# A change to a kernel

A Trainium2 kernel in raw Bass. Each change is traced through the code before it is run; then its result is given, and at the end why.

## The inputs

From the reference program:

~~~python
D_MODEL = 1024
BATCH = 1
SEQ = 512
DEPTH = 1
N_GROUPS = 4
GROUP_WIDTH = D_MODEL // N_GROUPS
HEAD_DIM = 64
GROUP_HEADS = GROUP_WIDTH // HEAD_DIM
CONV_CH = GROUP_WIDTH
CONV_WIDTH = 3
NSA_HEADS = GROUP_HEADS
CMP_LEN = 32
CMP_STRIDE = 16
SLC_LEN = 64
N_SLC = 16
WINDOW = 512
CMP_HIDDEN = GROUP_WIDTH
MLA_HEADS = GROUP_HEADS
Q_LORA = 3 * GROUP_WIDTH // 4
KV_LORA = GROUP_WIDTH // 2
NOPE_DIM = HEAD_DIM
ROPE_DIM = HEAD_DIM // 2
V_DIM = HEAD_DIM
ROPE_THETA = 10000.0
SB_HEADS = GROUP_HEADS
N_BUCKETS = 32
MAX_DISTANCE = 128
D_FF = 4 * D_MODEL
Q_BLOCK = 128
EPS = 1e-6
A_SIZES = [CONV_CH] * 3
NSA_SIZES = [NSA_HEADS * HEAD_DIM] + [HEAD_DIM] * 6 + [3 * NSA_HEADS]
MLA_SIZES = [Q_LORA, KV_LORA, ROPE_DIM]
SB_SIZES = [SB_HEADS * HEAD_DIM] * 3
IN_SIZES = A_SIZES + NSA_SIZES + MLA_SIZES + SB_SIZES
IN_COLS = sum(IN_SIZES)
f32 = jnp.float32
RET_HEADS = 4
RET_DK = 128
RET_DV = 256
RET_CHUNK = 128
GLA_HEADS = 4
GLA_DK = 128
GLA_DV = 256
GLA_RANK = 16
def setup_inputs(seed=0):
    out = dict(first_inputs(seed))
    for name, value in second_inputs(seed + 1).items():
        if name != "x":
            out[name + "_2"] = value
    return out
def setup_inputs(seed=0):
    import zlib
    import numpy as np
    out = dict(_drawn_inputs(seed))
    spreads = {}
    factors = {'conv_b': 3.803,
     'nsa_q_norm': 7.627,
     'nsa_k_norm': 7.966,
     'mla_q_a_norm': 5.567,
     'mla_kv_norm': 3.912,
     'mla_q_norm': 6.123,
     'mla_k_norm': 5.59,
     'norm2_w': 2.71,
     'ret_norm_w_2': 28.0,
     'ret_norm_b_2': 64.0,
     'gla_b_alpha_2': 13.322,
     'gla_norm_w_2': 27.656,
     'attn_sinks_2': 45.512,
     'rel_bias': 3.444,
     'out_norm_w': 3.502,
     'norm_mix_pre_2': 4.314,
     'norm_mix_post_2': 8.0,
     'norm_ffn_pre_2': 7.184,
     'norm_ffn_post_2': 8.0}
    for name, (base, spread) in spreads.items():
        noise = np.random.default_rng([zlib.crc32(name.encode()), seed]).standard_normal(out[name].shape)
        drawn = base * np.exp(spread * noise) if base else spread * noise
        out[name] = __import__('jax').numpy.asarray(drawn.astype(out[name].dtype))
    for name, factor in factors.items():
        out[name] = (out[name] * factor).astype(out[name].dtype)
    return out
~~~

## The kernel

This version passes the check below. Parts that the changes do not touch are left out, as marked.

~~~python
from contextlib import ExitStack
import numpy as np
import concourse.bass as bass
from concourse import mybir
ALU = mybir.AluOpType
ACT = mybir.ActivationFunctionType
F32 = mybir.dt.float32
F32R = mybir.dt.float32r
AX = mybir.AxisListType.X
P = 128
T = 512
NT = T // P
D = 1024
KD = D // P
# ... lines 15 to 18 left out
N_CMP = (T - CMP_LEN) // CMP_STRIDE + 1
NH = 4
HD = 64
# ... lines 22 to 25 left out
F2 = 2816 // P
HALF2 = F2 // 2
GC = 64
# ... lines 29 to 36 stand in the diff
    for name, n in (("norm1", 8), ("conv_w", 6), ("conv_b", 2), ("nsa_q", 1), ("nsa_k", 2), ("mla_qa", 2),
                    ("mla_kv", 1), ("mla_q", 1), ("mla_k", 1), ("out_norm", 8), ("norm2", 8), ("pos", 32),
                    ("pre", 8), ("post", 8), ("ret_w", 8), ("ret_b", 8), ("b_alpha", 4), ("gla_w", 8),
                    ("fpre", 8), ("fpost", 8), ("sinks", 16), ("head_of", 4)):
# ... lines 41 to 45 left out
def plan():
    order, slots = [], {}
# ... lines 48 to 50 left out
    def fm(name, src="h"):
        lin(name, "fm", 1, src)
    def together(names, src="h"):
        first = len(order)
        for name in names:
            fm(name, src)
        ends = order[first:]
        del order[first:]
        return (lambda k0, k1: ("fmk", tuple(names), src, k0, k1)), ends
    def quarters(name, src="h"):
# ... lines 61 to 68 left out
    def tm(name, ns, cols):
        return [lambda s=s: lin((name, "s", s), "tm", 1, name, cols, s, ns) for s in range(ns)]
    def sqs(key, n):
        return [("sq", key, c) for c in range(n)]
# ... lines 73 to 81 left out
        for i, step in enumerate(main):
# ... lines 83 to 86 left out
        for step in filler[n:]:
# ... lines 88 to 93 left out
    def F(name, src="h"):
        return lambda: fm(name, src)
    def run(steps):
        for step in steps:
            put(step)
# ... lines 99 to 106 left out
    part, ends = together(("kvc", "ksw"))
# ... lines 108 to 148 left out
    part, ends = together([("wout", c) for c in range(3)])
# ... lines 150 to 156 left out
    part, ends = together([("up1", 0, c) for c in range(3)])
    run([part(0, KD)] + ends)
    for half in range(2):
# ... lines 160 to 171 left out
    part, ends = together([("rq", 0), ("rk", 0), ("rq", 1)])
# ... lines 173 to 197 left out
    run([F(("wk", c)) for c in range(2)] + tm("wv", 2, 256))
    filler = branch(1, whole=quarters)[4:]
    for c, at in ((1, 0), (2, 3), (3, 5), (4, 8), (5, 10), (6, 13), (7, 15)):
        filler[4 * at:4 * at] = quarters(("wq", c))
    weave(attention([tuple(("swa", c, hf, qt) for hf in range(2)) for c in range(8) for qt in range(NT)]), filler)
    run(branch(2, [("swa_split", 0)]))
# ... lines 204 to 222 stand in the diff
N_SLOTS = sum(n for _, n in SLOTS.values())
WHOLE = [SLOTS[s[1]][0] for s in ORDER if s[0] == "cmp_up"]
# ... lines 225 to 238 stand in the diff
    def __init__(self, known):
        self.known = known
# ... lines 241 to 243 left out
    def did(self, name, *key, by=1):
        self.n[name] = self.n.get(name, 0) + by
        assert (name, key) not in self.at, (name, key)
        self.at[(name, key)] = self.n[name]
        return self.sem[name], by
    def after(self, name, *key):
        v = self.at.get((name, key)) or self.known.get((name, key))
        assert v or not self.known, (name, key)
        return self.sem[name], v or 1
# ... lines 253 to 256 left out
def _program(ctx, nc, a, known):
    C = Counts(known)
    did, after = C.did, C.after
# ... lines 260 to 270 left out
    def sb(name, shape, dt=F32):
        return ctx.enter_context(nc.sbuf_tensor(name, shape, dt))
    bank = [ctx.enter_context(nc.psum_tensor(f"bank{b}", [P, 512], F32)) for b in range(8)]
    x_sb = sb("x_sb", [P, KD, T])
    h_hi, h_lo = sb("h_hi", [P, KD, T], F32R), sb("h_lo", [P, KD, T], F32R)
# ... lines 276 to 278 left out
    ones = sb("ones", [P, P])
    ident = sb("ident", [P, P])
    sq = sb("sq", [P, 2, T])
    sq_sum = sb("sq_sum", [P, T])
    rstd_t = sb("rstd_t", [P, 3, T])
    tmp = sb("tmp", [P, 2, T])
    att_l = sb("att_l_t", [P, 4, T])
# ... lines 286 to 289 left out
    r_h = sb("r_h", [P, T])
    area = ExitStack()
    def sa(name, shape, dt=F32):
        return area.enter_context(nc.sbuf_tensor(name, shape, dt))
# ... lines 294 to 306 left out
    part = ExitStack()
    def sp_(name, shape, dt=F32):
        return part.enter_context(nc.sbuf_tensor(name, shape, dt))
# ... lines 310 to 317 left out
    def sm_(name, shape, dt=F32):
        return mla_first.enter_context(nc.sbuf_tensor(name, shape, dt))
# ... lines 320 to 330 left out
    def sn(name, shape, dt=F32):
        return nsa.enter_context(nc.sbuf_tensor(name, shape, dt))
# ... lines 333 to 342 left out
    cmp_s = sn("cmp_s_t", [P, 4, NT, NH])
# ... lines 344 to 354 left out
    merged = sa("merged_t", [P, KD, T])
# ... lines 356 to 359 left out
    def si(name, shape, dt=F32):
        return inner.enter_context(nc.sbuf_tensor(name, shape, dt))
# ... lines 362 to 366 left out
    def sg(name, shape, dt=F32):
        return fp.enter_context(nc.sbuf_tensor(name, shape, dt))
# ... lines 369 to 385 left out
    wv = si("wv", [P, NT, 256])
    alibi = si("alibi", [P, 16, 256])
    swa_o = wq
    inner.close()
    m_hl = [si("m_hi", [P, KD, T], F32R), si("m_lo", [P, KD, T], F32R)]
    inner.close()
# ... lines 392 to 398 stand in the diff
    def col(name, c=0, n=1, parts=P):
        return par[0:parts, PCOL[name] + c:PCOL[name] + c + n]
    tenants = {}
    n_tenants = [0] * 8
    def full(name):
        b, k = tenants[name]
        return C.sem[f"bank_full{b}"], k + 1
    def evacuated(name):
        b, k = tenants[name]
        return C.sem[f"bank_free{b}"], k + 1
    def release(name):
        return C.sem[f"bank_free{tenants[name][0]}"], 1
    def ps(name):
        return bank[tenants[name][0]]
    slot_done = {}
    def ev(name):
        return ("bank", name)
    norms = {
        "n1": ([x_sb[:, c] for c in range(KD)], P, T, ones, 1 / D, "eps", [("x", c // 2) for c in range(KD)]),
        "n2": ([x_sb[:, c] for c in range(KD)], P, T, ones, 1 / D, "eps", [ev(("wout", c)) for c in range(KD)]),
        "pre": ([x_sb[:, c] for c in range(KD)], P, T, ones, 1 / D, "eps",
                [ev(("down1", 1, c)) for c in range(KD)]),
# ... lines 421 to 427 stand in the diff
        "nq0": ([nq[:, 0]], P, T, ones64, 1.0, "eps*64", [ev("nq0")]),
        "nq1": ([nq[:, 1]], P, T, ones64, 1.0, "eps*64", [ev("nq1")]),
        "kcmp": ([cmp_k[:, 0, 0:N_CMP]], P, N_CMP, ones64, 1 / HD, "eps", [ev("cmp_k")]),
        "cq": ([cq[:, c] for c in range(2)], P, T, ones, 1 / 192, "eps", [ev("cq0"), ev("cqr")]),
        "ckv": ([ckv[:]], P, T, ones, 1 / P, "eps", [ev("ckv")]),
# ... lines 433 to 440 left out
    for g in range(4):
        srcs = ([ev(("ab", c)) for c in range(2)] if g == 0 else
# ... lines 443 to 447 left out
    for step in ORDER:
# ... lines 449 to 453 left out
    sq_use = {}
    for step in ORDER:
        if step[0] == "sq":
            sq_use[step[1:]] = len(sq_use)
    sq_uses = list(sq_use)
    def rstd(key):
        _, parts, cols, *_ = norms[key]
# ... lines 461 to 466 stand in the diff
        elif w[0] == "ev":
            eng.wait_ge(*after(w[1], *w[2:]))
        else:
            eng.wait_ge(C.sem[f"x_in{w[1]}"], 16)
# ... lines 471 to 492 left out
        _, c, hf, qt = u
# ... lines 494 to 509 left out
    SB_OFF = [0, 512, 896, 1152]
# ... lines 511 to 513 left out
    def _(pe):
        filled = list(range(8))
        def take(name):
            b = filled.pop(0)
            if n_tenants[b]:
                pe.wait_ge(C.sem[f"bank_free{b}"], n_tenants[b])
            tenants[name] = (b, n_tenants[b])
            n_tenants[b] += 1
            return bank[b]
        def fill(name, ins, keep=False):
            b = tenants[name][0]
            ins.then_inc(C.sem[f"bank_full{b}"], 1)
            if not keep:
                filled.append(b)
# ... lines 528 to 533 left out
        def mm(out, lhs, rhs, start, stop, **kw):
            return pe.matmul(out, lhs, rhs, start=start, stop=stop, **kw)
# ... lines 536 to 541 left out
        def slot_free(i, ins=None, name=None):
            if name is not None:
                slot_done[i] = full(name)
            else:
                ins.then_inc(*did("slot_used", i))
# ... lines 547 to 554 stand in the diff
                rhs = sq[0:parts, sq_use[(key, 0)] % 2, 0:cols]
            elif n_src == KD:
                pe.wait_ge(*after("sq_v", key, KD - 2))
                mm(out[:], one[:], sq_sum[:], True, False)
                pe.wait_ge(*after("sq_s", key, KD - 1))
                fill(("ms", key), mm(out[:], one[:], sq[:, sq_use[(key, KD - 1)] % 2], False, True))
# ... lines 561 to 571 left out
        seen_h, chunks_seen = "n1", set()
        for step in ORDER:
            stage = step[0]
            if stage == "bias_tables":
                pe.wait_ge(C.sem["misc_in"], 16 * N_MISC)
                pe.wait_ge(*after("bcast_v"))
# ... lines 578 to 580 left out
            elif stage == "norm":
                ms(step[1], len(norms[step[1]][0]))
            elif stage == "r_cols":
                key = step[1]
                pe.wait_ge(*after("rstd", key))
                out = take(("r_cols", key))
                for t in range(NT):
# ... lines 588 to 604 stand in the diff
            elif stage == "fmk":
                _, names, src, k0, k1 = step
                for name in names:
                    if k0 == 0:
                        slot_ready(SLOTS[name][0])
                        take(name)
                xh, xl = lin_src[src]
                blocks = [(k, name) for k in range(k0, min(k1, KD - 2)) for name in names]
                blocks += [(k, name) for name in names for k in range(max(k0, KD - 2), k1)]
                for k, name in blocks:
                    i = SLOTS[name][0]
# ... lines 616 to 622 stand in the diff
                        last = mm(ps(name)[:], wh, xl[:, k], False, k == KD - 1)
                    else:
                        x_chunk_ready(src, name, k)
                        last = mm3(ps(name)[:], wh, wl, xh[:, k], xl[:, k], k == 0, k == KD - 1)
                    if k == KD - 1:
                        fill(name, last)
# ... lines 629 to 642 left out
            elif stage == "tm":
                _, slot, name, cols, s, ns = step
# ... lines 645 to 925 left out
    def _(act):
# ... lines 927 to 935 left out
        def chain(ins):
            ins.then_inc(C.sem["s_chain"], 1)
            C.n["s_chain"] = C.n.get("s_chain", 0) + 1
            act.wait_ge(C.sem["s_chain"], C.n["s_chain"])
        def copy_out(name, dst, src_ap, scale=1.0):
            act.wait_ge(*full(name))
            act.activation(dst, src_ap, ACT.Copy, scale=scale).then_inc(*release(name))
        def sq_free(key, c):
# ... lines 944 to 960 stand in the diff
            functions("exp_ln")
            act.wait_ge(*full(("ms", key)))
# ... lines 963 to 965 left out
            if key == "n1":
                act.wait_ge(*after("table", "eps"))
            e = EPS_COL[eps]
            act.activation(rstd(key), ps(("ms", key))[0:parts, 0:cols], ACT.Ln, scale=scale,
                           bias=epst[0:parts, e:e + 1]).then_inc(*release(("ms", key)))
            act.wait_ge(*evacuated(("ms", key)))
            act.activation(rstd(key), rstd(key), ACT.Exp, scale=-0.5).then_inc(*did("rstd", key))
# ... lines 973 to 978 left out
        for step in ORDER:
# ... lines 980 to 987 left out
                for h in range(NH):
                    copy_out(("toep", h), toep[:, h], ps(("toep", h))[:])
# ... lines 990 to 999 stand in the diff
                square(*step[1:])
            elif stage == "fm":
# ... lines 1002 to 1032 left out
                elif key == "up1":
                    _, half, c = name
                    n = half * HALF1 + c
                    act.wait_ge(*full(name))
                    if n == 0:
                        act.wait_ge(*after("h_ready", "n2", KD - 1))
                    if n >= 2:
                        act.wait_ge(*after("hid", "down1", (n - 2) // HALF1, (n - 2) % HALF1))
                    act.activation(r1[:, n % 2], ps(name)[:], ACT.Relu).then_inc(*release(name))
                    act.wait_ge(*evacuated(name))
                    act.activation(r1[:, n % 2], r1[:, n % 2], ACT.Square).then_inc(*did("hid_s", name))
# ... lines 1044 to 1052 left out
                elif key in ("rg", "gg"):
# ... lines 1054 to 1059 left out
                    act.activation(sig[:, n % 2], ps(name)[:], ACT.Sigmoid).then_inc(*did("gate_s", name))
# ... lines 1061 to 1063 left out
                elif key == "gate":
# ... lines 1065 to 1069 left out
                    act.activation(sig[:, n % 2], ps(name)[:], ACT.Sigmoid).then_inc(*release(name))
# ... lines 1071 to 1074 left out
                elif name == "kvc":
                    act.wait_ge(*evacuated(name))
                    act.dma_start(kv_raw[HD:P, 0, 0:T - 1], kv_raw[0:HD, 0, 1:T]).then_inc(C.sem["kv_in"], 16)
                    act.dma_start(kv_raw[0:HD, 1], att_l[HD:P, 0]).then_inc(C.sem["kv_in"], 16)
                elif key == "wk":
                    if name[1] == 0:
                        act.wait_ge(*after("o_ready", 1, KD - 1))
                    copy_out(name, wk[:, name[1]], ps(name)[:])
# ... lines 1083 to 1096 stand in the diff
                    continue
                if name == ("rv", 0):
                    act.wait_ge(*full(("down1", 1, KD - 1)))
# ... lines 1100 to 1102 left out
                for t in range(NT):
                    if name == "v1":
                        if t == 0:
                            act.wait_ge(*evacuated(("r_cols", "n1")))
# ... lines 1107 to 1111 left out
                if name == "v1":
                    act.wait_ge(*evacuated(("v1", NT - 1)))
                    act.activation(gates[:], v1[:, :, 384:396], ACT.Exp, scale=-1.0).then_inc(*did("cmp_s", "g"))
            elif stage == "cmp_down":
                copy_out("cmp_k", cmp_k[:, 0, 0:N_CMP], ps("cmp_k")[:, 0:N_CMP])
            elif stage == "cmp_up":
# ... lines 1118 to 1122 left out
                act.activation(cmp_t[rows], ps(("cmp_u", kv))[rows, 0:256], ACT.Exp,
                               scale=-1.0).then_inc(*did("cmp_s", kv))
# ... lines 1125 to 1135 left out
            elif stage == "cmp_scores":
                act.wait_ge(*after("cmp_v", "l"))
                act.activation(cmp_p[:, :, :, 0:N_CMP], cmp_p[:, :, :, 0:N_CMP], ACT.Exp).then_inc(*did("cmp_s", "exp"))
# ... lines 1139 to 1197 left out
            elif stage == "x_again":
                act.wait_ge(*full(("nsa_o", 1) if step[1] == 0 else ("r", NH - 1, 0)))
                cc = slice(4 * step[1], 4 * step[1] + 4)
                act.dma_start(x_sb[:, cc], a["x"][:, cc]).then_inc(C.sem["x_back"], 16)
# ... lines 1202 to 1233 left out
    def _(dve):
        def chain(ins):
            ins.then_inc(C.sem["v_chain"], 1)
            C.n["v_chain"] = C.n.get("v_chain", 0) + 1
            dve.wait_ge(C.sem["v_chain"], C.n["v_chain"])
        def own(name, *key):
            dve.wait_ge(*after(name, *key))
        def split(t, hi, lo, *event):
            chain(dve.tensor_copy(hi, t))
            dve.tensor_tensor(lo, t, hi.bitcast(F32), ALU.subtract).then_inc(*did(*event))
# ... lines 1244 to 1255 stand in the diff
                    own("sq_v", key, c - 1)
                dve.tensor_tensor(sq_sum[0:parts, 0:cols], b[0] if c == 1 else sq_sum[0:parts, 0:cols], b[1],
                                  ALU.add).then_inc(*did("sq_v", key, c))
        def scaled(key, dst, src, w, parts=P):
            return dve.scalar_tensor_tensor(out=dst, in0=src, scalar=w, in1=rstd(key), op0=ALU.mult, op1=ALU.mult)
        for i, v in enumerate(EPS_VAL):
            ins = dve.memset(epst[:, i:i + 1], v)
        ins.then_inc(*did("table", "eps"))
        dve.memset(ones[:], 1.0).then_inc(*did("ones_set"))
# ... lines 1265 to 1268 left out
        dve.memset(rb[N_BUCKETS:N_BUCKETS + 1, :], NEG).then_inc(*did("bcast_v"))
        last_h = None
        for step in ORDER:
            stage = step[0]
            if stage == "bias_tables":
                dve.memset(y[:, 5:8], 0.0).then_inc(*did("zeros"))
                for n, (c0, w) in enumerate(TAB):
                    dve.wait_ge(*full(("tab", n)))
                    dve.tensor_copy(tab[:, c0:c0 + w], ps(("tab", n))[0:NH, 0:w]).then_inc(*release(("tab", n)))
            elif stage == "sq":
# ... lines 1279 to 1285 stand in the diff
            elif stage == "r_cols":
                key = step[1]
                dve.wait_ge(*full(("r_cols", key)))
                dve.tensor_copy(r_col[:, 0:NT], ps(("r_cols", key))[:, 0:NT]).then_inc(*release(("r_cols", key)))
            elif stage in ("apply_h", "y_out"):
                key = step[1] if stage == "apply_h" else "y"
                if last_h is not None:
                    dve.wait_ge(*full(last_h))
                chunks = range(KD) if stage == "apply_h" else (2 * step[1], 2 * step[1] + 1)
# ... lines 1295 to 1302 stand in the diff
                    scaled(nk, tmp[:, c % 2], src, w).then_inc(*did(*event))
                    return event
                own("rstd", nk)
                event = normed(chunks[0])
                for c in chunks:
                    t = tmp[:, c % 2]
                    own(*event)
                    dve.tensor_copy(h_hi[:, c], t).then_inc(*did("h_hi", key, c))
# ... lines 1311 to 1313 left out
                    dve.tensor_tensor(h_lo[:, c], t, h_hi[:, c].bitcast(F32), ALU.subtract)\
                       .then_inc(*did("h_ready", key, c))
                own("h_ready", key, chunks[-1])
            elif stage == "fm":
# ... lines 1318 to 1321 left out
                if name == "kvc":
# ... lines 1323 to 1326 left out
                    dve.tensor_tensor(att_l[HD:P, 0], ps(name)[HD:P, :], r_h[HD:P], ALU.mult).then_inc(*release(name))
                    dve.wait_ge(*evacuated(name))
                elif name in ("ksw", "nq0", "nq1", "cq0", "ckv", "sk0", "sk1"):
# ... lines 1330 to 1332 left out
                    dve.tensor_tensor(dst, ps(name)[:], r_h[:], ALU.mult).then_inc(*release(name))
                    dve.wait_ge(*evacuated(name))
                elif name in ("sq0", "sq1"):
                    dve.wait_ge(*full(name))
                    dve.scalar_tensor_tensor(out=s_qk[:, int(name[2])], in0=ps(name)[:], scalar=HD ** -0.5, in1=r_h[:],
                                             op0=ALU.mult, op1=ALU.mult).then_inc(*release(name))
                    dve.wait_ge(*evacuated(name))
                elif name == "cqr":
# ... lines 1341 to 1343 left out
                    dve.tensor_tensor(kr[HD:QKD, 0], ps(name)[HD:QKD, :], r_h[HD:QKD], ALU.mult).then_inc(*release(name))
                    dve.wait_ge(*evacuated(name))
                elif key in ("ac", "au", "ab"):
# ... lines 1347 to 1349 left out
                    if key == "ac":
                        if c == 0:
                            chain(dve.memset(conv_t[:], 0.0))
                        ins = dve.tensor_tensor(conv_t[:, 1, 2:2 + T], ps(name)[:], r_h[:], ALU.mult)
                    elif key == "au":
                        ins = dve.tensor_tensor(v, ps(name)[:], conv_t[:, 1, 2:2 + T], ALU.mult)
                    else:
                        own("conv_y", c)
                        ins = dve.tensor_tensor(y[:, c], ps(name)[:], conv_t[:, 1, 2:2 + T], ALU.mult)
                    ins.then_inc(*release(name))
                    dve.wait_ge(*evacuated(name))
                elif key == "wout":
# ... lines 1362 to 1364 left out
                    dve.wait_ge(*full(name))
                    dve.tensor_tensor(x_sb[:, c], ps(name)[:], x_sb[:, c], ALU.add).then_inc(*release(name))
# ... lines 1367 to 1372 stand in the diff
                    own("hid_s", name)
                    if half == 1 and c == 0:
                        dve.wait_ge(*full(("down1", 0, KD - 1)))
                    if half == 0 and c == 0:
                        dve.wait_ge(*full(("wout", KD - 1)))
                    split(r1[:, (half * HALF1 + c) % 2], hid1[0][:, c], hid1[1][:, c], "hid", "down1", half, c)
                elif key in ("rg", "gg"):
# ... lines 1380 to 1382 left out
                    dve.tensor_tensor(silu[:, e], ps(name)[:], sig[:, n % 2], ALU.mult).then_inc(*release(name))
                    dve.wait_ge(*evacuated(name))
                elif key == "br":
# ... lines 1386 to 1389 left out
                    t = merged[:, m] if b == 0 else tmp[:, n % 2]
                    ins = dve.tensor_tensor(t, ps(name)[:], sig[:, n % 2], ALU.mult)
                    ins.then_inc(*release(name))
                    dve.wait_ge(*evacuated(name))
                    if b:
# ... lines 1395 to 1400 stand in the diff
                    own("gate_s", ("fg", half, c))
# ... lines 1402 to 1409 stand in the diff
                    dve.wait_ge(*evacuated(name))
                    split(t, hid2[0][:, c], hid2[1][:, c], "hid", "down2", half, c)
            elif stage == "tm" and step[4] < step[5] - 1:
                continue
            elif stage == "tm" and step[2] == "v1":
# ... lines 1415 to 1417 left out
                dve.reciprocal(gates[:], gates[:]).then_inc(*did("gate_v"))
# ... lines 1419 to 1421 left out
            elif stage == "down":
# ... lines 1423 to 1425 left out
                if name[0] == "down1" or name[1] == 1:
# ... lines 1427 to 1429 left out
                    dve.tensor_tensor(dst, ps(nm)[:], dst, ALU.add).then_inc(*release(nm))
                else:
                    dve.tensor_copy(f_acc[:, o], ps(nm)[:]).then_inc(*release(nm))
            elif stage == "cmp_x":
# ... lines 1434 to 1438 left out
                cols = slice(512 * kv, 512 * kv + 512)
                t = cmp_x[:, cols].rearrange("p (j n) -> p j n", n=32)
                chain(dve.memset(cmp_x[:, cols], 0.0))
                for half in range(2):
                    ins = dve.tensor_tensor(t[:, 8 * half:8 * half + 8, 0:N_CMP],
                                            v4[:, :, 0, half:half + N_CMP],
                                            pos[:, 8 * half:8 * half + 8, None].to_broadcast([P, 8, N_CMP]), ALU.add)
                ins.then_inc(*did("cmpx", kv))
                own("cmpx", kv)
            elif stage == "nsa_apply" and step[1] == "ksw":
                own("rstd", "ksw")
                rs = rstd("ksw")
                for dst, p0 in ((kw_d, HD), (ks_d, 0)):
                    ins = dve.scalar_tensor_tensor(out=dst[p0:p0 + HD], in0=ks_d[p0:p0 + HD], scalar=col("nsa_k", 1)[p0:p0 + HD],
# ... lines 1453 to 1512 left out
                dve.tensor_tensor(p3, p3, bc(0), ALU.subtract).then_inc(*did("cmp_v", "l"))
# ... lines 1514 to 1519 left out
                dve.tensor_tensor(p3, p3, bc(3), ALU.mult).then_inc(*did("cmp_v", "p"))
# ... lines 1521 to 1543 left out
                        dve.tensor_scalar(sm[:, 1:2], sm[:, 0:1], -1.0, None, ALU.mult).then_inc(*did("att_n", u))
# ... lines 1545 to 1558 left out
                        dve.tensor_scalar(L, L, sm[:, 3:4], None, ALU.mult).then_inc(*did("att_p", u))
# ... lines 1560 to 1564 left out
            elif stage == "mla_lora":
                own("rstd", "cq")
                for c in range(2):
                    ins = scaled("cq", cq[:, c], cq[:, c], col("mla_qa", c))
# ... lines 1569 to 1599 left out
            elif stage == "sb_scores":
                _, pair, kt = step
                w = T - kt * P
                for h in (2 * pair, 2 * pair + 1):
# ... lines 1604 to 1607 left out
                    sp = sb_sp[:, h % 2, SB_OFF[kt]:SB_OFF[kt] + w]
# ... lines 1609 to 1637 left out
            elif stage in ("ret_out", "gla_out"):
# ... lines 1639 to 1644 left out
                for e in range(2):
# ... lines 1646 to 1648 left out
                    ins = scaled(key, t, src, col("ret_w" if ret else "gla_w", c))
                    ins.then_inc(*did("ret_done" if ret else "gla_done", h, e))
                    own("ret_done" if ret else "gla_done", h, e)
                    if ret:
                        ins = dve.scalar_tensor_tensor(out=t, in0=t, scalar=col("ret_b", c), in1=silu[:, e],
                                                       op0=ALU.add, op1=ALU.mult)
                    else:
                        ins = dve.tensor_tensor(t, t, silu[:, e], ALU.mult)
# ... lines 1657 to 1662 left out
            elif stage == "gla_decay":
# ... lines 1664 to 1667 left out
                dve.tensor_scalar(g_eb, ps(("gz", h))[:], col("b_alpha", h), 0.0, ALU.add, ALU.min)\
                   .then_inc(*release(("gz", h)))
# ... lines 1670 to 1690 left out
            elif stage == "gla_turn":
                h = step[1]
                dve.wait_ge(*full(("ga_s", h)))
                dve.tensor_tensor(ga_m, ps(("ga_s", h))[:].rearrange("p (m i) -> p m i", m=NT),
                                  gmask[:, None, :].to_broadcast([P, NT, P]), ALU.mult).then_inc(*release(("ga_s", h)))
            elif stage == "gla_chunks":
                h = step[1]
                for n in range(NGC - 1):
                    dve.wait_ge(*full(("kv", h, n)))
                    src = ps(("kv", h, n))[:, 0:256]
                    if n == 0:
                        ins = dve.tensor_copy(g_st[:, 0], src)
                    else:
                        dve.wait_ge(*evacuated(("kv", h, n - 1)))
                        a_n = g_eb[:, (n + 1) * GC - 1:(n + 1) * GC]
# ... lines 1706 to 1739 stand in the diff
            w = [col("conv_w", 2 * k + c) for k in range(3)]
            pool.tensor_tensor(v, v, r_h[:], ALU.mult).then_inc(*did("p_conv", c, 0))
            pool.wait_ge(*after("p_conv", c, 0))
            pool.tensor_scalar(yc, v, w[2], col("conv_b", c), ALU.mult, ALU.add).then_inc(*did("p_conv", c, 1))
            for k in (1, 0):
                pool.tensor_scalar(t, conv_t[:, 0, k:k + T], w[k], None, ALU.mult).then_inc(*did("p_conv", c, 2, k))
                pool.wait_ge(*after("p_conv", c, 2, k))
                pool.tensor_tensor(yc, yc, t, ALU.add).then_inc(*did("p_conv", c, 3, k))
# ... lines 1748 to 1755 stand in the diff
            if n >= SPL:
                pool.wait_ge(*slot_done[SPLIT[n - SPL]])
            hi, lo, raw = w_hi[:, RING[i]], w_lo[:, RING[i]], w_raw[:, n % RAW]
# ... lines 1759 to 1765 stand in the diff
            sp.dma_start(w_raw[:, i], a["w"][i]).then_inc(C.sem[f"w_landed{i}"], 16)
        for g in range(4):
            sp.dma_start(x_sb[:, 2 * g:2 * g + 2], a["x"][:, 2 * g:2 * g + 2]).then_inc(C.sem[f"x_in{g}"], 16)
        for step in ORDER:
            stage = step[0]
            name = step[1]
            if stage in ("fm", "tm", "cmp_up") or (stage == "down" and step[3] == 0):
                first, count = SLOTS[name]
                for i in range(first, first + count):
                    if i in WHOLE:
                        u = WHOLE.index(i)
                        if u >= NW:
                            sp.wait_ge(*slot_done[WHOLE[u - NW]])
                        sp.dma_start(u_raw[u % NW], a["w"][i]).then_inc(C.sem[f"u_landed{u % NW}"], 16)
                        continue
                    n = SPLIT.index(i)
                    if n >= RAW:
                        sp.wait_ge(*after("w_lo", SPLIT[n - RAW]))
                    if n >= FIRST_LOADS:
                        sp.dma_start(w_raw[:, n % RAW], a["w"][i]).then_inc(C.sem[f"w_landed{n % RAW}"], 16)
            if name == (("rv", 0), "s", 0):
                sp.wait_ge(*full(("down1", 1, KD - 1)))
                sp.dma_start(decay[:], a["decay"]).then_inc(C.sem["late_in"], 16)
            if name == ("br", 0, 2):
                sp.wait_ge(*after("o_ready", 0, KD - 1))
                sp.wait_ge(C.sem["late_in"], 16)
                for t, src in ((wa2, "wa2"), (gscan, "gscan"), (gmask, "gmask")):
                    sp.dma_start(t[:], a[src]).then_inc(C.sem["late_in"], 16)
                sp.wait_ge(C.sem["late_in"], 16 * 4)
            if stage == "tm" and name == ("wv", "s", 1):
                sp.wait_ge(*full(("gla_o", 3, 1)))
                sp.wait_ge(*after("o_ready", 1, KD - 1))
# ... lines 1798 to 1805 stand in the diff
N_CONST = 1
N_MISC = 2
# ... lines 1808 to 1853 left out
def _weights(v):
# ... lines 1855 to 1857 left out
    ab, ac, au, nq, kc, vc, ks, vs, kw, vw, ng, cq, ckv, kr, sq, sk, sv = [
# ... lines 1859 to 1873 left out
    for half in range(2):
# ... lines 1875 to 1881 left out
    rq, rk, rv, rg, gq, gk, gv, gg, ga, sq, sk, sv, gate = [w2[:, at[i]:at[i + 1]] for i in range(len(sizes))]
# ... lines 1883 to 1893 left out
    sq = sq.reshape(D, 16, HD)[:, pairs].reshape(D, 1024)
# ... lines 1895 to 1909 left out
    for half in range(2):
# ... lines 1911 to 1920 left out
def _params(v):
    f = v["x"].dtype
    cols = lambda w: np.pad(w, (0, -len(w) % P)).reshape(-1, P).T
    twice = lambda w: np.concatenate([w, w])[:, None]
    pos = v["cmp_pos"][0].reshape(2, 16, P)
    parts = [cols(v["norm1_w"][0]),
# ... lines 1927 to 1936 left out
    return np.ascontiguousarray(np.concatenate(parts, axis=1).astype(f))
# ... lines 1938 to 1971 left out
~~~

## The check

Each version is built for the chip and then run in the instruction-level simulator with its race detector on. The run must end, and the outputs must be finite and agree with the reference within bounds. A version can fail by a data race, a semaphore race, a deadlock, NaN or inf, wrong values, a read of memory that it has not written, or a refusal by the build. The simulator fills memory that was never written with NaN and refuses most reads of bytes that still belong to an earlier tile. The race detector takes semaphore waits and drains, with what follows from them, as order. Queue order serves between TensorE's matmuls and transposes, except in the row-tile case below; on another engine it does not order a compute instruction's write after an earlier compute instruction's read, whatever the distance. It also counts as data races, when nothing orders them, two engines on one PSUM bank and 32-partition quadrant, reads included; two matmuls from different row tiles of one tiling mode into one bank and quadrant; and two Pool instructions in which different Q7 cores both read or both write the same 16 partitions, the cores being counted from each operand's start partition. A wait on an engine's compute instruction covers its earlier compute instructions. Most reads of SBUF or PSUM bytes last written under another tensor's name are refused, padding included.

## Change 1, to the kernel above

~~~diff
--- before.py
+++ after.py
@@ -29,8 +29,6 @@
 NGC = T // GC
 RAW = 3
 SPL = 3
-POOLED = (4, 7)
-POOLED_ORDER = (0, 1, 2, 4, 3, 5, 7, 6)
 PCOL = {}
 def _columns():
     at = 0
@@ -204,19 +202,18 @@
     for c in range(KD):
         run([F(("wout2", c), "m"), ("sq", "post", c)])
     order.append(("norm", "post"))
-    for c in POOLED_ORDER:
-        run([("residual", "post", c), ("sq", "fpre", c)])
-    order.append(("norm", "fpre"))
-    order.append(("apply_h", "fpre", "fpre"))
+    for c in range(KD):
+        run([("residual", "post", c), ("u", "fpre", c)])
     part, ends = together([("fg", 0, 0), ("fu", 0, 0), ("fg", 0, 1)])
-    run([part(0, KD)] + ends + [F(("fu", 0, 1))])
+    alone, end = together([("fu", 0, 1)])
+    run([part(0, KD)] + sqs("fpre", KD) + [alone(0, KD), ("norm", "fpre")] + ends + end)
     for half in range(2):
         for c in range(2 * (half == 0), HALF2):
             fm(("fg", half, c))
             fm(("fu", half, c))
         down(("down2", half), HALF2, "fpost")
     order.append(("norm", "fpost"))
-    for c in POOLED_ORDER:
+    for c in range(KD):
         order.append(("residual", "fpost", c))
     return order, slots
 ORDER, SLOTS = plan()
@@ -225,14 +222,13 @@
 SPLIT = [i for i in range(N_SLOTS) if i not in WHOLE]
 RING = {i: n % SPL for n, i in enumerate(SPLIT)}
 NW = 3
-UNNORMED = ("n1",)
+UNNORMED = ("n1", "fpre")
 FIRST_LOADS = 2
 TOGETHER = {name for step in ORDER if step[0] == "fmk" for name in step[1]}
-PE_SUM = ("fpre",)
-U_WEIGHT = {"n1": "norm1"}
+U_WEIGHT = {"n1": "norm1", "fpre": "fpre"}
 SEMAPHORES = """x_in0 x_in1 x_in2 x_in3 x_back ones_set r_cols mask_in mixer_in kv_in ksw_in kr_in zeros table_out sq_pe const_in wqb_in misc_in late_in bias_in y_out
 w_hi w_lo slot_used v_chain s_chain sq_s sq_v rstd rstd_used ms_lo
-h_t h_hi h_ready x_pool p_chain bias_v bcast_v gate_v nsa_v cmpx cmp_s cmp_v att_l att_n att_exp att_p att_tr att_done
+h_t h_hi u_hi h_ready x_pool p_chain bias_v bcast_v gate_v nsa_v cmpx cmp_s cmp_v att_l att_n att_exp att_p att_tr att_done
 lora mla_k mla_q mla_rot sb_sp sb_exp sb_a sb_pe conv_y y_ready p_conv hid_s hid x_ready ret_s ret_a ret_d ret_done sil
 o_ready m_ready gla_v gla_s gla_kd gla_st gla_a gla_done prod gate_s merged merged_hl q_s swa_s ft lo_t table""".split()
 class Counts:
@@ -392,7 +388,7 @@
     mixers.close()
     f_acc = merged
     hid2 = [si("hid2_hi", [P, HALF2, T], F32R), si("hid2_lo", [P, HALF2, T], F32R)]
-    sig2 = si("sig2", [P, 2, T])
+    sig2, sig_g = si("sig2", [P, 2, T]), si("sig_g", [P, 2, T])
     inner.close()
     area.close()
     lin_src = {"h": (h_hi, h_lo), "o": o_hl, "m": m_hl}
@@ -421,7 +417,7 @@
         "post": ([merged[:, c] for c in range(KD)], P, T, ones, 1 / D, "eps",
                  [ev(("wout2", c)) for c in range(KD)]),
         "fpre": ([x_sb[:, c] for c in range(KD)], P, T, ones, 1 / D, "eps",
-                 [("ev", "x_pool" if c in POOLED else "x_ready", "post", c) for c in range(KD)]),
+                 [("ev", "x_ready", "post", c) for c in range(KD)]),
         "fpost": ([f_acc[:, c] for c in range(KD)], P, T, ones, 1 / D, "eps",
                   [ev(("down2", 1, c)) for c in range(KD)]),
         "ksw": ([ks_d], P, T, ones64, 1 / HD, "eps", [ev("ksw")]),
@@ -461,6 +457,15 @@
         if key in UNNORMED:
             return r_h[0:parts, 0:cols]
         return rstd_t[0:parts, ring_at[key] % 3, 0:cols]
+    def h_free(eng, key):
+        last = None
+        for step in ORDER[:ORDER.index(("u", key, 0))]:
+            if step[0] == "fm" and step[2] == "h":
+                last = step[1]
+            elif step[0] == "tm":
+                last = (step[2], NT - 1)
+        if last is not None:
+            eng.wait_ge(*full(last))
     def wait_src(eng, w):
         if w[0] == "bank":
             eng.wait_ge(*evacuated(w[1]))
@@ -547,8 +552,6 @@
                 slot_done[i] = after("slot_used", i)
         def ms(key, n_src):
             srcs, parts, cols, one, *_ = norms[key]
-            if key in PE_SUM:
-                return
             out = take(("ms", key))
             if n_src == 1:
                 pe.wait_ge(*after("sq_s", key, 0))
@@ -588,17 +591,7 @@
                     last = mm(out[:, t:t + 1], r_h[0:1, t * P:(t + 1) * P], ones[0:1, 0:1], True, True,
                               skip_group_check=True)
                 fill(("r_cols", key), last)
-            elif stage == "sq" and step[1] in PE_SUM:
-                _, key, c = step
-                first, final = c == POOLED_ORDER[0], c == POOLED_ORDER[-1]
-                out = take(("ms", key)) if first else ps(("ms", key))
-                pe.wait_ge(*after("sq_s", key, c))
-                ins = mm(out[:], ones[:], sq[:, sq_use[(key, c)] % 2], first, final)
-                if final:
-                    fill(("ms", key), ins)
-                else:
-                    ins.then_inc(*did("sq_pe", key, c))
-            elif stage == "apply_h":
+            elif stage in ("apply_h", "u"):
                 seen_h = step[1]
             elif stage == "y_out":
                 seen_h = "y"
@@ -616,7 +609,7 @@
                     wsl = slice(k * P, (k + 1) * P)
                     wh, wl = w_hi[:, RING[i], wsl], w_lo[:, RING[i], wsl]
                     if src == "h" and ("h_ready", seen_h, k) not in chunks_seen:
-                        pe.wait_ge(*after("h_hi", seen_h, k))
+                        pe.wait_ge(*after("u_hi" if seen_h in UNNORMED else "h_hi", seen_h, k))
                         mm(ps(name)[:], wh, xh[:, k], k == 0, False)
                         mm(ps(name)[:], wl, xh[:, k], False, False)
                         x_chunk_ready(src, name, k)
@@ -944,17 +937,20 @@
             u = sq_use[(key, c)]
             if u >= 2:
                 k2, c2 = sq_uses[u - 2]
-                if len(norms[k2][0]) == 1 or c2 == (POOLED_ORDER[-1] if k2 in PE_SUM else KD - 1):
+                if len(norms[k2][0]) == 1 or c2 == KD - 1:
                     act.wait_ge(*full(("ms", k2)))
-                elif k2 in PE_SUM:
-                    act.wait_ge(*after("sq_pe", k2, c2))
                 else:
                     act.wait_ge(*after("sq_v", k2, max(c2, 1)))
         def square(key, c):
             srcs, parts, cols, one, scale, eps, waits = norms[key]
-            wait_src(act, waits[c])
+            src = srcs[c]
+            if (key, c) == ("post", KD - 1):
+                act.wait_ge(*full(("wout2", c)))
+                src = ps(("wout2", c))[:]
+            else:
+                wait_src(act, waits[c])
             sq_free(key, c)
-            act.activation(sq[0:parts, sq_use[(key, c)] % 2, 0:cols], srcs[c], ACT.Square)\
+            act.activation(sq[0:parts, sq_use[(key, c)] % 2, 0:cols], src, ACT.Square)\
                .then_inc(*did("sq_s", key, c))
         def norm(key):
             srcs, parts, cols, one, scale, eps, waits = norms[key]
@@ -990,10 +986,12 @@
             elif stage == "u":
                 _, key, c = step
                 srcs, waits = norms[key][0], norms[key][6]
+                if c == 0:
+                    h_free(act, key)
                 wait_src(act, waits[c])
                 act.activation(h_hi[:, c], srcs[c], ACT.Copy, scale=col(U_WEIGHT[key], c))\
-                   .then_inc(*did("h_hi", key, c))
-                if c == KD - 1:
+                   .then_inc(*did("u_hi", key, c))
+                if (key, c) == ("n1", KD - 1):
                     act.dma_start(onehot[:], a["onehot"]).then_inc(C.sem["misc_in"], 16)
                     act.dma_start(rb[0:N_BUCKETS, :], a["rel_bias"]).then_inc(C.sem["misc_in"], 16)
             elif stage == "sq":
@@ -1083,14 +1081,11 @@
                 elif key == "fg":
                     _, half, c = name
                     n = half * HALF2 + c
-                    act.wait_ge(*full(name))
-                    if n == 0:
-                        act.wait_ge(*full(("swa_o", 7)))
-                        act.wait_ge(*after("h_ready", "fpre", KD - 1))
+                    act.wait_ge(*evacuated(name))
                     if n >= 2:
                         act.wait_ge(*evacuated(("fu", (n - 2) // HALF2, (n - 2) % HALF2)))
                     functions("sigmoid")
-                    act.activation(sig2[:, n % 2], ps(name)[:], ACT.Sigmoid).then_inc(*did("gate_s", name))
+                    act.activation(sig_g[:, n % 2], sig2[:, n % 2], ACT.Sigmoid).then_inc(*did("gate_s", name))
             elif stage == "tm":
                 _, _, name, _, s, ns = step
                 if s < ns - 1:
@@ -1244,12 +1239,12 @@
             own(*event)
         def squares(key, c):
             srcs, parts, cols, *_ = norms[key]
-            if 0 < c < KD - 1 and key not in PE_SUM:
+            if 0 < c < KD - 1:
                 own("sq_s", key, c)
                 b = [sq[0:parts, sq_use[(key, x)] % 2, 0:cols] for x in (c - 1, c)]
                 if c == 1:
                     for k2 in reversed(norm_order[:norm_at[key]]):
-                        if len(norms[k2][0]) > 1 and k2 not in PE_SUM:
+                        if len(norms[k2][0]) > 1:
                             dve.wait_ge(*full(("ms", k2)))
                             break
                 else:
@@ -1279,7 +1274,10 @@
                 squares(*step[1:])
             elif stage == "u":
                 _, key, c = step
-                own("h_hi", key, c)
+                if c == 0:
+                    h_free(dve, key)
+                wait_src(dve, norms[key][6][c])
+                own("u_hi", key, c)
                 dve.scalar_tensor_tensor(out=h_lo[:, c], in0=norms[key][0][c], scalar=col(U_WEIGHT[key], c),
                                          in1=h_hi[:, c].bitcast(F32), op0=ALU.mult, op1=ALU.subtract)\
                    .then_inc(*did("h_ready", key, c))
@@ -1295,8 +1293,6 @@
                 nk = step[1] if stage == "apply_h" else ("y", step[1])
                 def normed(c):
                     src, w = (y[:, c], col("out_norm", c)) if key == "y" else (x_sb[:, c], col(step[2], c))
-                    if key == "fpre" and c in POOLED:
-                        dve.wait_ge(*after("x_pool", "post", c))
                     if c - 2 >= chunks[0]:
                         own("h_ready", key, c - 2)
                     event = ("rstd_used", nk) if c == chunks[-1] else ("h_t", key, c)
@@ -1367,6 +1363,8 @@
                 elif key == "wout2":
                     c = name[1]
                     dve.wait_ge(*full(name))
+                    if c == KD - 1:
+                        own("sq_s", "post", c)
                     dve.tensor_copy(merged[:, c], ps(name)[:]).then_inc(*release(name))
                 elif key == "up1":
                     _, half, c = name
@@ -1395,6 +1393,14 @@
                         chain(dve.tensor_tensor(merged[:, m], merged[:, m], t, ALU.add))
                     if b == 2:
                         split(merged[:, m], m_hl[0][:, m], m_hl[1][:, m], "m_ready", m)
+                elif key == "fg":
+                    _, half, c = name
+                    n = half * HALF2 + c
+                    if n == 0:
+                        own("rstd", "fpre")
+                    dve.wait_ge(*full(name))
+                    dve.tensor_tensor(sig2[:, n % 2], ps(name)[:], r_h[:], ALU.mult).then_inc(*release(name))
+                    dve.wait_ge(*evacuated(name))
                 elif key == "fu":
                     _, half, c = name
                     n = half * HALF2 + c
@@ -1402,8 +1408,8 @@
                     if half == 1 and c == 0:
                         dve.wait_ge(*full(("down2", 0, KD - 1)))
                     s = sig2[:, n % 2]
-                    dve.tensor_tensor(s, ps(("fg", half, c))[:], s, ALU.mult).then_inc(*release(("fg", half, c)))
-                    dve.wait_ge(*evacuated(("fg", half, c)))
+                    chain(dve.tensor_tensor(s, s, sig_g[:, n % 2], ALU.mult))
+                    chain(dve.tensor_tensor(s, s, r_h[:], ALU.mult))
                     dve.wait_ge(*full(name))
                     t = tmp[:, n % 2]
                     dve.tensor_tensor(t, ps(name)[:], s, ALU.mult).then_inc(*release(name))
@@ -1706,34 +1712,23 @@
                         ins = dve.scalar_tensor_tensor(out=g_st[:, n], in0=g_st[:, n - 1], scalar=a_n, in1=src,
                                                        op0=ALU.mult, op1=ALU.add)
                     ins.then_inc(*release(("kv", h, n)))
-            elif stage == "residual" and step[2] not in POOLED:
+            elif stage == "residual":
                 _, key, c = step
                 own("rstd", key)
-                mine = [k for k in POOLED_ORDER if k not in POOLED]
-                n = mine.index(c)
-                if n >= 2:
-                    own("x_ready", key, mine[n - 2])
-                t = tmp[:, n % 2]
+                if c >= 2:
+                    own("x_ready", key, c - 2)
+                t = tmp[:, c % 2]
                 ins = scaled(key, t, merged[:, c], col(key, c))
-                if c == mine[-1]:
+                if c == KD - 1:
                     ins.then_inc(*did("rstd_used", key))
                     own("rstd_used", key)
                 else:
                     chain(ins)
                 dve.tensor_tensor(x_sb[:, c], x_sb[:, c], t, ALU.add).then_inc(*did("x_ready", key, c))
-                if c == mine[-1]:
+                if c == KD - 1:
                     own("x_ready", key, c)
     @block.gpsimd
     def _(pool):
-        def residual(key):
-            pool.wait_ge(*after("rstd", key))
-            for c in POOLED:
-                pool.tensor_tensor(sq_sum[:], merged[:, c], rstd(key), ALU.mult).then_inc(*did("p_chain", key, c, 0))
-                pool.wait_ge(*after("p_chain", key, c, 0))
-                pool.tensor_scalar(sq_sum[:], sq_sum[:], col(key, c), None, ALU.mult).then_inc(*did("p_chain", key, c, 1))
-                pool.wait_ge(*after("p_chain", key, c, 1))
-                pool.tensor_tensor(x_sb[:, c], x_sb[:, c], sq_sum[:], ALU.add).then_inc(*did("x_pool", key, c))
-                pool.wait_ge(*after("x_pool", key, c))
         def conv(c):
             pool.wait_ge(*evacuated(("au", c)))
             v, yc, t = conv_t[:, 0, 2:2 + T], conv_t[:, 1, 2:2 + T], y[:, c]
@@ -1748,8 +1743,6 @@
                 pool.wait_ge(*after("p_conv", c, 3, k))
             pool.tensor_tensor(yc, yc, r_h[:], ALU.mult).then_inc(*did("conv_y", c))
         for n, i in enumerate(SPLIT):
-            if i == SLOTS[("fg", 0, 1)][0] + 1:
-                residual("post")
             if i in (SLOTS[("ab", 0)][0] + 2, SLOTS[("ab", 1)][0] + 2):
                 conv(1 if i > SLOTS[("ab", 1)][0] else 0)
             pool.wait_ge(C.sem[f"w_landed{n % RAW}"], 16 * (n // RAW + 1))
@@ -1759,7 +1752,6 @@
             pool.tensor_scalar(hi, raw, 1.0, 0.0, ALU.mult, ALU.add).then_inc(*did("w_hi", i))
             pool.wait_ge(*after("w_hi", i))
             pool.tensor_tensor(lo, raw, hi.bitcast(F32), ALU.subtract).then_inc(*did("w_lo", i))
-        residual("fpost")
     @block.sync
     def _(sp):
         for i in range(FIRST_LOADS):
@@ -1798,8 +1790,8 @@
                 for c in range(8):
                     sp.dma_start(alibi[:, 2 * c:2 * c + 2], a["alibi"][:, 2 * c:2 * c + 2])\
                       .then_inc(C.sem[f"alibi_in{c}"], 16)
-        for c in POOLED_ORDER:
-            sp.wait_ge(*after("x_pool" if c in POOLED else "x_ready", "fpost", c))
+        for c in range(KD):
+            sp.wait_ge(*after("x_ready", "fpost", c))
             sp.dma_start(a["y"][:, c], x_sb[:, c]).then_inc(C.sem["y_out"], 16)
         sp.wait_ge(C.sem["y_out"], 16 * KD)
     return C.at
~~~

### Trace

1. Hunks in order.
- `POOLED`, `POOLED_ORDER` removed.
- `plan`: `residual post c` then `u fpre c`; `fmk` of three names, `sqs("fpre")`, `fmk` of `("fu",0,1)`, `norm fpre`, then the `fm` ends; `fpost` residuals in order 0..7.
- `UNNORMED`, `U_WEIGHT` gain `fpre`; `PE_SUM` removed; semaphore `u_hi` added.
- `sig_g` [128,2,512] fp32 added.
- `fpre` sources wait on `x_ready`.
- `h_free` added.
- PE: `PE_SUM` paths removed; `u` sets `seen_h`; `fmk` waits on `u_hi`.
- ACT: `sq_free` simplified; `square("post",7)` reads the PSUM bank of `("wout2",7)`; `u` gains `h_free`, `u_hi`; `fg` reads `sig2`, writes `sig_g`.
- DVE: `squares` covers `fpre`; `u` gains waits; `wout2` c=7 waits `sq_s`; new `fg` branch; `fu` multiplies by `sig_g`, `r_h`; `residual` takes all chunks.
- Pool: `residual` removed. SP: stores wait `x_ready`.

2. Two engines on the bank of `("wout2",7)`? ACT waits `full`, reads, increments `sq_s`. DVE has `own("sq_s", "post", c)` before its copy, which releases the bank. The Trainium skill, PSUM — Partial Sum Buffer, counts reads against reads as a collision; that wait serialises them. ACT's `sq_free("post",7)` needs `sq_v post 5`, earlier on DVE, so no cycle forms.

3. `residual`/`u` loop. c=0: DVE `own("rstd","post")`, writes `tmp[:,0]`, chain, adds, `x_ready`. ACT `u` waits `h_free` and `x_ready post 0`, writes `h_hi[:,0]`. DVE waits `u_hi`, writes `h_lo[:,0]`. c=2 reuses `tmp[:,0]` after `own("x_ready", key, 0)`. c=7 uses `rstd_used`. `h_free` picks the last `fm` with source `"h"` or the last `tm`; `fill` sits on a group's last matmul and matmuls complete in program order. Earlier `fmk` groups have `fm` ends in ORDER after them. The `h_hi`/`h_lo` overwrite is ordered if the branch steps (left out) are `fm` steps. Earlier `tmp` readers in `br` precede chained DVE instructions, whose waits cover them.

4. `sq` ring for `fpre`. ACT `square("fpre",0)`: u−2 is `("post",6)`, wait `sq_v post 6`. `("fpre",1)`: `full(("ms","post"))`. c=2 waits `sq_v fpre 1`; c=7 waits `sq_v fpre 5`. Slot of c=7 equals that of c=5, read last by `sq_v` 5; for c≥2 the operand used is only `b[1]`. DVE c=1 waits `full` of the previous multi-source `ms`, which is `post`, before rewriting `sq_sum`. PE `ms` waits `sq_v fpre 6` and `sq_s fpre 7`. Each reuse has its wait.

5. Banks. `part` takes three banks, `alone` a fourth, `ms fpre` a fifth; there are 8, and earlier tenants (`wout2`, `ms post`) are released without dependence on `fpre`. No bank cycle.

6. Weight ring, `SPL = 3`, `RAW = 3`. Let `fg00`, `fu00`, `fg01` be split indices n0, n0+1, n0+2. SP loads in `fm` order: `fg00`, `fu00`, `fg01`, `fu01`. The `SLOTS` numbering follows the `fm` calls in `together`: the same order. Pool n0+3 waits `slot_done[n0]`, which is `full(fg00)` or a PE `slot_used` increment; lines 629–642 are left out. If it were incremented only at the `fm` end of `fg00`, `alone` ahead of the ends would wait for ever. `TOGETHER` and `slot_free(i, name=...)` record `full(name)`, met at the end of `part`. The printed lines give no cycle.

7. `seen_h`. After the `u` steps it is `"fpre"`, so PE waits `u_hi fpre k`, then `x_chunk_ready`. For `n1` it starts as `"n1"`, in `UNNORMED`, and ACT now increments `u_hi`. Names agree.

8. `r_h` is rewritten by ACT `norm("fpre")`. Its earlier readers are first-layer DVE and Pool work, whose results feed `wout` and so every later wait. Lines 963–965, the ring waits of `norm`, and the construction of `ring_at` are left out. DVE reads `r_h` after `own("rstd", "fpre")` at n=0.

9. Gate pipeline, `HALF2 = 11`, n = 0..21. Order: `fg0, fu0, fg1, fu1, fg2…`.
- DVE `fg` n waits `full`, writes `sig2[:, n%2]`, releases, waits `evacuated`.
- ACT waits `evacuated(fg n)`, reads `sig2[n%2]`, writes `sig_g[n%2]`; for n≥2 it waits `evacuated(fu n−2)`, which follows the chained read of `sig_g`.
- DVE `fu` n: `own("gate_s", …)` precedes the in-place write of `s`, ordering it after ACT's read.
- DVE `fg` n=2 writes `sig2[:,0]`, last read by `fu0`'s `tensor_tensor(t, ps(name)[:], s)`; `dve.wait_ge(*evacuated(name))` follows that read.
- `tmp[n%2]` in `fu` n: last read by `split` of `fu` n−2; the later `evacuated(fg n)` wait covers it. At n=0, `own("x_ready", key, 7)` covers the residuals.
- Each bank is released once: `fg` in the new branch, `fu` as before.

10. Removed waits at n=0: `full(("swa_o", 7))` and `h_ready fpre 7`, guarding the aliasing of `sig2` onto earlier tensors. DVE now writes `sig2` after `rstd fpre`, which follows `ms fpre`, `wout2`, `m_ready` and all attention. ACT writes `sig_g` after that DVE write. `sig_g` lies after 2·11·2048 + 4096 = 49152 bytes of `inner`; its predecessors are mixer tensors, finished by then. `hid2` aliases `m_hl`; `full(fu0)` follows the `wout2` matmuls on PE. Both halves of `sig2` and `sig_g` are written under their own names before reads.

11. Space. `hid2` + `sig2` + `sig_g` = 45056 + 4096 + 4096 = 53248 bytes, allocated after `mixers.close()`. The total cannot be formed; growth is 4096 bytes in a late scope.

12. Values. `h = x·w` unnormalised; g = `ps(fg)·r_h`; s = g·sigmoid(g)·`r_h`; t = `ps(fu)·s`. `r_h` holds the per-token factor in all partitions (ones-matmul), with tokens on the free axis for `fm`. This equals silu(g)·u. The `h_hi` + `h_lo` split mirrors `n1`, column `fpre` exists with 8 entries. Squares of `post` 7 from PSUM equal those from `merged`.

13. Legality. DVE reads one PSUM input per instruction; ACT Square reads PSUM; all operands start at partition 0.

14. `fpost` residual. c=0 writes `tmp[:,0]` after `own("rstd","fpost")`, downstream of all `hid` events. `x_sb` readers (ACT and DVE `u`, squares) precede `rstd fpre`. SP waits `x_ready fpost c`. Unused `x_pool`, `sq_pe`, `p_chain` remain declared only.

15. Semaphore counts. `sq_s`, `u_hi`, `gate_s` have ACT as the printed incrementer; `h_hi` is now DVE only; `x_ready` DVE only. `evacuated(fg n)` counts one release per tenant, and the next tenant's release needs a new fill.

16. Weighing. No printed line leaves an access unordered. The riskiest new access is the shared read of the `("wout2",7)` bank, closed by `own("sq_s", "post", c)`; next is the `sig2` rewrite, closed by the `evacuated` wait in `fu`. Residual risk lies in left-out lines: `norm` ring waits, slot release for `alone`, SBUF room. The forecast is a pass.

Verdict before the run: it passes the check (chance of passing: 66 in 100).

### Result

The version passed the check.

## Why change 1 passed

A near version failed with a data race:

~~~text
PsumBankConflict: PSUM bank conflict (core 0): Activation READ(bank2) and the earlier DVE READ(bank2) both use PSUM bank 2, partitions 0-31, and nothing orders them: the earlier instruction is DVE instruction #1202 and engine Activation is only synchronized with DVE instructions through #1200.
Prior Instruction I-14145 : DVE TensorCopy wait:S[bank_full2]>=72 out=[dt.float32@merged_t_set+3584:[[4096, 128], [1, 512]]] in=[dt.float32@bank2_set:[[512, 128], [1, 512]]]  update:S[bank_free2]++1
[cut]
~~~

From that version to this one:

~~~diff
--- before.py
+++ after.py
@@ -1364,4 +1364,6 @@
                     c = name[1]
                     dve.wait_ge(*full(name))
+                    if c == KD - 1:
+                        own("sq_s", "post", c)
                     dve.tensor_copy(merged[:, c], ps(name)[:]).then_inc(*release(name))
                 elif key == "up1":
~~~

The weakest place is the bank of `("wout2", 7)`. The change makes ACT's `square("post", 7)` read `ps(("wout2", c))[:]` directly, while DVE copies the same bank into `merged[:, c]`. Both engines wait on `full` of that name, so one increment frees both at once.

The rule stands in the check and in the Trainium skill, PSUM — Partial Sum Buffer: two engines on one bank and quadrant collide, reads against reads included, and colliding readers mostly get wrong data.

The line that keeps it right is `own("sq_s", "post", c)` under `if c == KD - 1`. DVE copies only after ACT's Square has completed. It also delays `release(name)`, so PE cannot refill the bank under ACT's read.

The near version lacks those two lines. Its message names a DVE TensorCopy from `bank2` into `merged_t` at offset 3584 = 7 × 512, chunk 7, whose only listed wait is `bank_full2`. The Activation read is not named in the printed part; the two lines that clear the report wait for the `sq_s` of that Square, so it is that Square. Activation was synchronized with DVE through #1200 and the copy is #1202. That fits ACT's latest wait on DVE being `evacuated` of `("wout2", 6)` in the Square of chunk 6: DVE's copy of chunk 6, its `sq_v` add of chunk 6 and its copy of chunk 7 follow one another, and `sq_free` for chunk 7 asks only for the earlier `sq_v` of chunk 5. Before the change, ACT read `merged` after `evacuated`, so only DVE read this bank. The simulator pass settles nothing about the chip.

The trace in hindsight. Step 2 decided it: it found the shared read of the `("wout2",7)` bank and closed it with `own("sq_s", "post", c)`, the line the near version lacks. Step 8 is incomplete: it names only DVE and Pool as earlier readers of `r_h`, but PE's `r_cols` matmuls read `r_h[0:1, t * P:(t + 1) * P]` too. They come before `evacuated(("r_cols", "n1"))`, which ACT waits for at `v1`, so its conclusion stands. Recounted: 2·11·2048 + 4096 = 49152, plus 4096 = 53248; n runs 0..21.

Steps resting on left-out lines: 3 (branch steps assumed to be `fm`), 6 (slot release for `alone`, inferred from `TOGETHER`), 8 (ring waits of `norm`), 10 (what lay under `sig_g`), 11 (SBUF total). The pass settles these for the build and the simulator: no deadlock, no race reported, room enough.

To carry over. When a change moves an engine's read from the SBUF copy to the PSUM bank itself, list every engine that touches that bank after the `full` wait. Check that a wait orders the two reads and that the release follows both.
